# A change to a kernel

A Trainium2 kernel in raw Bass. Each change is traced through the code before it is run; then its result is given, and at the end why.

## The inputs

From the reference program:

~~~python
D_MODEL = 1024
BATCH = 1
SEQ = 1024
DEPTH = 1
DEC_BATCH = 8
DEC_SEQ = 4
PAST_LEN = 8192
PAGE_SIZE = 128
S5_WIDTH = D_MODEL // 4
S5_GROUP = 16
S5_GROUPS = S5_WIDTH // S5_GROUP
S5_STATE = 64
S5_DT_MIN = 1e-3
S5_DT_MAX = 1e-1
RW_WIDTH = D_MODEL // 2
RW_HEAD = 64
RW_HEADS = RW_WIDTH // RW_HEAD
RW_DECAY_LORA = 32
RW_AAA_LORA = 32
RW_GATE_LORA = 64
RW_COLS = 3 * RW_WIDTH + RW_DECAY_LORA + RW_AAA_LORA + RW_GATE_LORA
RW_SPLITS = (RW_WIDTH, 2 * RW_WIDTH, 3 * RW_WIDTH, 3 * RW_WIDTH + RW_DECAY_LORA,
             3 * RW_WIDTH + RW_DECAY_LORA + RW_AAA_LORA)
RW_GN_EPS = 1e-5 * RW_HEAD
HG_WIDTH = D_MODEL // 4
HG_HEAD = 64
HG_HEADS = HG_WIDTH // HG_HEAD
HG_CHUNK = 16
HG_GATE_FLOOR = 1e-30
N_BRANCH = 3
IN_COLS = S5_WIDTH + RW_COLS + 4 * HG_WIDTH + N_BRANCH * D_MODEL
D_FF = 256 * ((8 * D_MODEL // 3 + 255) // 256)
CONV_W = 3
RMS_EPS = 1e-6
F32 = jnp.float32
kernel_name = 'hybrid_s5_rwkv7_hgrn2_convffn_step'
~~~

The reference program's inputs, by name, type and shape:

~~~text
x_prompt: float32 [1, 1024, 1024]
x_sample: float32 [8, 4, 1024]
c_prompt: float32 [1, 1024]
c_sample: float32 [8, 1024]
state_s5: float32 [1, 8, 16, 64, 2]
state_rwkv_shift: float32 [1, 8, 1664]
state_rwkv: float32 [1, 8, 8, 64, 64]
state_hgrn: float32 [1, 8, 4, 64, 64]
state_ffn_conv: float32 [1, 8, 2, 5632]
w_ada: float32 [1, 1024, 6144]
b_ada: float32 [1, 6144]
g_mix: float32 [1, 1024]
g_ffn: float32 [1, 1024]
w_in: float32 [1, 1024, 6016]
s5_lambda_re: float32 [1, 16, 64]
s5_lambda_im: float32 [1, 16, 64]
s5_log_dt: float32 [1, 16]
s5_b_re: float32 [1, 16, 64, 16]
s5_b_im: float32 [1, 16, 64, 16]
s5_c_re: float32 [1, 16, 16, 64]
s5_c_im: float32 [1, 16, 16, 64]
s5_d: float32 [1, 256]
s5_w_glu: float32 [1, 256, 256]
s5_b_glu: float32 [1, 256]
rw_mu: float32 [1, 1664]
rw_w0: float32 [1, 512]
rw_w2: float32 [1, 32, 512]
rw_a0: float32 [1, 512]
rw_a2: float32 [1, 32, 512]
rw_g2: float32 [1, 64, 512]
rw_k_k: float32 [1, 512]
rw_k_a: float32 [1, 512]
rw_r_k: float32 [1, 8, 64]
rw_ln_w: float32 [1, 512]
rw_ln_b: float32 [1, 512]
hg_lb: float32 [1, 256]
hg_norm: float32 [1, 256]
w_lift_a: float32 [1, 256, 1024]
w_lift_b: float32 [1, 512, 1024]
w_lift_c: float32 [1, 256, 1024]
w_out: float32 [1, 1024, 1024]
w_up: float32 [1, 1024, 5632]
conv_w: float32 [1, 3, 5632]
conv_b: float32 [1, 5632]
w_down: float32 [1, 2816, 1024]
final_g: float32 [1024]
~~~

## The kernel

This version passes the check below. Parts that the changes do not touch are left out, as marked.

~~~python
import math
from contextlib import ExitStack
import concourse.bass as bass
from concourse import mybir
F32 = mybir.dt.float32
BF16 = mybir.dt.bfloat16
ALU = mybir.AluOpType
ACT = mybir.ActivationFunctionType
MUL, ADD, SUB, MAX = ALU.mult, ALU.add, ALU.subtract, ALU.max
P = 128
D = 1024
KT = D // P
# ... lines 13 to 15 left out
T = TP + TS
# ... lines 17 to 28 left out
RCH = 64
# ... lines 30 to 71 left out
def trunk(nc, I, O):
    ctx = ExitStack()
    def sb(name, shape, dt=F32):
        return ctx.enter_context(nc.sbuf_tensor(name, shape, dt))
    with ctx:
# ... lines 77 to 102 left out
        AR = 24220
        arena = sb("arena", [P, AR])
        def carve(off, *shape):
            n = math.prod(shape)
            assert off + n <= AR, (off, shape)
            a = arena[:, off:off + n]
# ... lines 109 to 112 left out
        ps = ctx.enter_context(nc.psum_tensor("ps", [P, 8, 512], F32))
        pb = [ps[:, i, :] for i in range(8)]
        sems = {}
        def sem(name):
            if name not in sems:
                sems[name] = ctx.enter_context(nc.semaphore(name))
            return sems[name]
# ... lines 120 to 181 left out
        X, XT = carve(16164, 16, RCH), carve(17188, 16, RCH)
        VB, Kt_ = carve(18212, 2, 2, 2, 4, RCH), carve(20260, 16, RCH)
        Yb, LT = carve(1065, 16, RCH), carve(3195, 16, RCH)
        LTm, Gm, Sb = carve(7332, 16, RCH), carve(8868, 16, RCH), carve(10404, 16, RCH)
        W0, U0, YT = Gm, Yb, LT
# ... lines 187 to 263 left out
        def odd_gate(i):
            return chunks[i][0] == "gate" and chunks[i][1] % 2 == 1
        def arrival(i):
            return "w_in2" if odd_gate(i) else f"w_in{i % 2}"
        def freed_by(i):
            k, c, _ = chunks[i]
            if k == "lora":
                return index[("gate", 2)]
            if k == "gate" and c < 2:
                return index[("hg", 0)]
            if k == "gate" and c != 4:
                return index[("gate", c - 2)]
            return i - 2
        loads = []
        total = {}
        for i, (k, c, _) in enumerate(chunks):
            total[arrival(i)] = total.get(arrival(i), 0) + 16 * len(wsrc(k, c))
            loads.append(total[arrival(i)])
        def wslot(i, off, n, cols):
            off += 2048 if odd_gate(i) else 0
            return W[:, i % 2, off:off + n * cols].rearrange("p (k c) -> p k c", k=n)
        def gcol(g):
            return slice(g * GW, (g + 1) * GW)
        def xrows(i):
            return P if i < 8 else TS
        def xsrc(i):
            return I["x_prompt"][0][P * i:P * (i + 1), :] if i < 8 else I["x_sample"].rearrange("n t d -> (n t) d")
        def xrow(i):
            return Y[0:P, i, 0:D] if i < 8 else xr[0:TS, 0, :]
        gst = Z[0][:, 0:T].rearrange("p (b t) -> p b t", b=3)
        gates = nc.dram_tensor("gates", [24, P, T], F32, kind="Internal").ap()
        xres = nc.dram_tensor("xres", [KT, P, T], F32, kind="Internal").ap()
        fine = fine.rearrange("p (r j t) -> p r j t", r=2, j=NJ)
        coarse = coarse.rearrange("p (r j t) -> p r j t", r=2, j=NJ)
        ctab, stab, mtab = (Y[:, 2:8, :].rearrange("p a b -> p (a b)")[:, NJ * M * i:NJ * M * (i + 1)] for i in range(3))
        res_t = sb("res_t", [P, TS])
        ldt = sb("ldt", [NJ, 2])
        pflag = sb("pflag", [P, 1])
        eps = sb("eps", [P, 1])
        flag = sb("flag", [P, 1])
        def level_at(j, l, s):
            return 10 * j + 2 * (l - 1) + s + 1
        def hg_group(n):
            return n // 6, n % 6
        def half_of(h):
# ... lines 309 to 314 stand in the diff
            return NC // 2 * (c % 2) + c // 2
        def pcol(c):
            return slice(RCH * pos(c), RCH * (pos(c) + 1))
        def lane(c):
            return 8 * (c // 8) + 4 * (c % 2) + c % 8 // 2
        def vb(c, kind):
            return VB[:, c // 8, c % 2, kind, c % 8 // 2, :]
        def col64(n):
            return slice(RCH * n, RCH * (n + 1))
        rs9 = hT[:, 0, 0:XQ]
        def in_two(x):
            return x.rearrange("p (g t) -> p g t", g=2)
        M11, M12, M21, M22 = (MG[:, 4 * a:4 * a + 4, HT * b:HT * (b + 1)] for a in range(2) for b in range(2))
        hflat = hT[:, :, :].rearrange("p a b -> p (a b)")
        MT2, MT3, MT1 = (four(hflat[:, 2112 * i:2112 * (i + 1)]) for i in range(3))
        MT4 = M12
        SM = [S124[0], [four(hflat[:, 6336 + 512 * i:6848 + 512 * i]) for i in range(3)]]
        part = [Yf[:, HT * i:HT * (i + 1)] for i in range(3)]
        def out_blocks(r):
            w = wslot(index[("out", r // 2)], 0, 8, 512)
            return [w[:, 4 * b:4 * b + 4, P * (2 * (r % 2) + a):P * (2 * (r % 2) + a + 1)]
                    for a in range(2) for b in range(2)]
        def out_product(r, x):
            return signals[index[("out", r // 2)]] + PRODUCTS * (r % 2) + x
        def blocks(r):
            w = wslot(index[("up", 2 * (r // 2))], 2048 * (r % 2), 8, 256)
            return [w[:, 4 * b:4 * b + 4, P * a:P * (a + 1)] for a in range(2) for b in range(2)]
        def product(r, x):
            return signals[index[("up", 2 * (r // 2))]] + PRODUCTS * (r % 2) + x
        def slots(r):
            return [2 * ((x - r) % 3) for x in range(3)]
        def corner(r, a, b):
            u = Uab[2 * (r % 2) + a]
            return in_two(u[:, 2 + HT * b:2 + HT * (b + 1)])
        def dec_of(u):
            return u[:, 2 + T:UL].rearrange("p (n t) -> p n t", t=LS + 2)
        def wide(b):
            return ps[:, b:b + 3, :].rearrange("p b t -> p (b t)")
        tiles = lambda x: x.rearrange("p (k c) -> p k c", c=HT)
        def down_in(half, a, b, k0, k1):
            K = down_k(half)
            return FFh[:, K * a + k0:K * a + k1, HT * b:HT * (b + 1)]
        def down_k(half):
            m0, m1 = HALVES[half]
            return (m1 - m0) // 2
# ... lines 360 to 399 left out
        def _(sp):
# ... lines 401 to 484 left out
            for u in range(3 * KT):
# ... lines 486 to 490 left out
                sp.dma_start(home, gates[KT * (u % 3) + u // 3]).then_inc(sem(f"sg_in{u % 3}"), 16)
# ... lines 492 to 538 left out
            def step(ins):
                done[0] += 1
                ins.then_inc(sem("pool_step"), 1)
                pool.wait_ge(sem("pool_step"), done[0])
# ... lines 543 to 671 left out
        def _(pe):
            readers = {}
            last_read = {}
            def take(*banks):
                for b in banks:
                    if b in last_read:
                        pe.wait_ge(sem(last_read[b][0]), last_read[b][1])
            def give(name, *banks):
                readers[name] = readers.get(name, 0) + 1
                for b in banks:
                    last_read[b] = (name, readers[name])
            def mm(out, lhsT, rhs, start=True, stop=True):
                return nc.tensor.matmul(out, lhsT, rhs, start=start, stop=stop, skip_group_check=True)
# ... lines 685 to 778 left out
            readers["xn_ready"] = KT - 1
# ... lines 780 to 920 left out
            def updates(t):
# ... lines 922 to 924 left out
                for c in range(NC):
                    for hh in range(2):
                        mm(wide(3)[half_of(hh), pcol(c)], Ktok[side(c, hh), pos(c), :], Vtok[side(c, hh), pos(c), :])
# ... lines 928 to 932 left out
            def outputs(t):
# ... lines 934 to 936 left out
                for c in range(NC):
                    for hh in range(2):
                        m = mm(wide(0)[half_of(hh), pcol(c)], Vtok[side(c, hh), pos(c), :], att[side(c, hh), pcol(c)],
# ... lines 940 to 1005 left out
            for j in range(4):
# ... lines 1007 to 1022 left out
                def gates(lo, hi):
                    for n in range(lo // KT, (hi - 1) // KT + 1):
                        gates_part(4 + 2 * j + n // 6, n % 6, max(lo - KT * n, 0), min(hi - KT * n, KT))
# ... lines 1026 to 1045 left out
                def both(bt):
                    for c in range(8 * bt, 8 * bt + 8):
                        for hh in range(2):
                            yield c, c % 2, c % 8 // 2, half_of(hh), side(c, hh)
                take(4, 5)
                for bt in range(2):
                    for c, par_, i, hp, sd in both(bt):
                        m = mm(pb[4 + par_][sd, col64(c // 2)], ARp[hp, c, 0, :], Bp[hp, c, :])
                m.then_inc(sem("la_done"), 1)
                give("la_ev", 4, 5)
                def with_a_r(src, bt, b):
                    take(b, b + 1)
                    for c, par_, i, hp, sd in both(bt):
                        m = mm(pb[b + par_][sd, P * i:P * (i + 1)], src[hp, c, :],
# ... lines 1060 to 1062 left out
                def values_b(bt):
                    take(0, 1)
                    for kind, src in ((0, Vp), (1, Bp)):
                        for c, par_, i, hp, sd in both(bt):
                            m = mm(pb[par_][sd, col64(4 * kind + i)], src[hp, c, :], idS[hp, :])
                    m.then_inc(sem("tk_done"), 1)
                    give("tk_ev", 0, 1)
                def x_turned(bt, b):
                    take(b, b + 1)
                    for c, par_, i, hp, sd in both(bt):
                        m = mm(pb[b + par_][hp, col64(i)], X[sd, pos(c), :], idS[sd, :])
                    m.then_inc(sem("tk_done"), 1)
                    give("tk_ev", b, b + 1)
                gates(0, 3)
                pe.wait_ge(sem("pads_ready"), 4 * j + 2)
                with_a_r(Bp, 0, 2)
                gates(3, 6)
                pe.wait_ge(sem("pads_ready"), 4 * j + 3)
                take(0, 1)
                for bt in range(2):
                    for c, par_, i, hp, sd in both(bt):
                        m = mm(pb[par_][sd, col64(c // 2)], Kp[hp, c, :], idS[hp, :])
                m.then_inc(sem("tk_done"), 1)
                give("tk_ev", 0, 1)
                gates(6, 8)
                with_a_r(Bp, 1, 4)
                gates(8, 11)
                pe.wait_ge(sem("la_ev"), 5 * j + 1)
                x_turned(0, 0)
                gates(11, 14)
                x_turned(1, 2)
                gates(14, 16)
                with_a_r(Kp, 0, 4)
                gates(16, 19)
                pe.wait_ge(sem("pads_ready"), 4 * j + 4)
                values_b(0)
                gates(19, 22)
                with_a_r(Kp, 1, 2)
                gates(22, 24)
                values_b(1)
                take(4, 5)
                for bt in range(2):
                    for c, par_, i, hp, sd in both(bt):
                        m = mm(pb[4 + bt][hp, col64(4 * par_ + i)], ARp[hp, c, 0, :], idS[hp, :])
                m.then_inc(sem("tk_done"), 1)
                give("tk_ev", 4, 5)
                def yy(l, s):
                    pe.wait_ge(sem("lt_ready"), level_at(j, l, s))
                    if l > 1:
                        pe.wait_ge(sem("zx_ev"), 8 * j + 2 * (l - 2) + s + 1)
                    take(2 * s, 2 * s + 1)
                    for c, par_, i, hp, sd in both(s):
                        m = mm(pb[2 * s + par_][hp, col64(i)], LT[sd, lane(c), :], X[sd, pos(c), :])
                    m.then_inc(sem("yy_done"), 1)
                    give("yy_ev", 2 * s, 2 * s + 1)
                def zt_ready(l, s):
                    pe.wait_ge(sem("yy_ev"), level_at(j, l, s))
                    if l == 1:
                        pe.wait_ge(sem("tk_ev"), 6 * j + 2 + s)
                    else:
                        pe.wait_ge(sem("zt_ev"), level_at(j, l - 1, s))
                def zx(l, s):
                    zt_ready(l, s)
                    take(2 * s, 2 * s + 1)
                    for c, par_, i, hp, sd in both(s):
                        m = mm(pb[2 * s + par_][sd, col64(4 + i)], XT[hp, lane(c), :], Yb[hp, lane(c), :])
                    m.then_inc(sem("zx_done"), 1)
                    give("zx_ev", 2 * s, 2 * s + 1)
                def xt_turned(l, s):
                    pe.wait_ge(sem("zx_ev"), 8 * j + 2 * (l - 1) + s + 1)
                    take(4, 5)
                    for c, par_, i, hp, sd in both(s):
                        m = mm(pb[4 + par_][hp, col64(4 * s + i)], X[sd, pos(c), :], idS[sd, :])
                    m.then_inc(sem("zt_done"), 1)
                    give("zt_ev", 4, 5)
                def zt(l, s):
                    zt_ready(l, s)
                    take(4 + s)
                    for c, par_, i, hp, sd in both(s):
                        m = mm(pb[4 + s][hp, col64(4 * par_ + i)], Yb[hp, lane(c), :], XT[hp, lane(c), :])
                    m.then_inc(sem("zt_done"), 1)
                    give("zt_ev", 4 + s)
                last = LEVELS - 1
                yy(1, 0)
                yy(1, 1)
                pe.wait_ge(sem("la_ev"), 5 * (j + 1))
                pe.wait_ge(sem("tk_ev"), 6 * j + 5)
                take(6, 7)
                for s in range(2):
                    for c, par_, i, hp, sd in both(s):
                        m = mm(pb[6 + par_][hp, col64(c // 2)], KA[sd, lane(c), 0, :], vb(c, 0)[sd, :])
                m.then_inc(sem("wy_done"), 1)
                give("wy_ev", 6, 7)
                for l in range(1, last):
                    for s in range(2):
                        zx(l, s)
                        k = 3 * KT + 3 * (2 * (l - 1) + s)
                        gates(k, k + 3)
                        yy(l + 1, s)
                        xt_turned(l, s)
                gates(48, 52)
                zt(last, 0)
                zt(last, 1)
                pe.wait_ge(sem("cs_ready"), 2)
                ada_rows(8 + j, 7)
                pe.wait_ge(sem("tk_ev"), 6 * (j + 1))
                for s in range(2):
# ... lines 1170 to 1194 stand in the diff
                m.then_inc(sem("gm_done"), 1)
                give("gm_ev", 0, 1)
                pe.wait_ge(sem("u0_ev"), j + 1)
                for s in range(2):
                    for c, par_, i, hp, sd in both(s):
                        m = mm(pb[4 + par_][hp, col64(c // 2)], vb(c, 1)[sd, :], U0[sd, pos(c), :], False, False)
                m.then_inc(sem("gm_done"), 1)
                readers["s_ready"] = 16 * j + 15
                give("s_ready", 4, 5)
                def quads(c):
                    for x in (c, c + 1):
                        for hh in range(2):
                            yield x, x % 2, half_of(hh), side(x, hh)
                def y_part(c):
                    for x, par_, hp, sd in quads(c):
                        mm(pb[2 + par_][hp, col64(x // 2)], vb(x, 0)[sd, :], KA[sd, lane(x), 1, :], c == 0, False)
                    for x, par_, hp, sd in quads(c):
                        m = mm(pb[2 + par_][hp, col64(x // 2)], U0[sd, pos(x), :], LA[sd, lane(x), 1, :], False, False)
                    return m
                def ar_part(s):
                    for c, par_, i, hp, sd in both(s):
                        m = mm(pb[par_][hp, col64(c // 2)], YT[sd, pos(c), :], LA[sd, lane(c), 1, :])
                    return m
                def y_carried(c):
                    return heads(lambda hp: mm(pb[2 + c % 2][hp, col64(c // 2)], Sb[hp, c - 1, :], ARp[hp, c, 1, :], False, True))
                gt1 = pb[1][:, 320:320 + P].rearrange("p (a t) -> p a t", a=2)
                take(2, 3)
                for c in range(0, 8, 2):
                    y_part(c)
                for c in range(1, 16):
                    par_, i = c % 2, c // 2
                    pe.wait_ge(sem("s_ready"), 16 * j + c)
                    if c == 1:
                        pe.wait_ge(sem("gm_ev"), j + 1)
                    heads(lambda hp: mm(pb[4 + par_][hp, col64(i)], Gm[hp, pos(c), :], Sb[hp, c - 1, :], False, True))\
                        .then_inc(sem("ds_done"), 1)
                    if c == 1:
                        y_part(8)
                        y_part(10)
                    elif c == 2:
                        y_part(12)
                        y_part(14).then_inc(sem("y_part"), 1)
                    elif c == 3:
                        take(0, 1)
                        ar_part(0)
                    elif c == 4:
                        ar_part(1).then_inc(sem("gm_done"), 1)
                        readers["ar_ready"] = 4 * j + 3
                        give("ar_ready", 0, 1)
# ... lines 1244 to 1250 stand in the diff
                            pe.wait_ge(sem("ar_ready"), 4 * (j + 1))
                        y_carried(2 * c - 17)
                        y_carried(2 * c - 16)
                    if c == 9:
                        take(0)
                        for x, src in enumerate((Vp, Bp, Kp)):
                            m = heads(lambda hp: mm(pb[0][hp, 64 * x:64 * x + 64], src[hp, 16, :], idS[hp, :]))
                        m.then_inc(sem("dec_done"), 1)
                        give("dec_copied", 0)
                    elif c == 10 or c == 11:
                        if c == 10:
                            take(1)
                        x, src = c - 10, (Bp, Kp)[c - 10]
                        heads(lambda hp: mm(pb[1][hp, P * x:P * (x + 1)], src[hp, 16, :],
                                            ARp[hp, 16, :, :].rearrange("p a b -> p (a b)")))
                        if c == 11:
                            heads(lambda hp: mm(pb[1][hp, 2 * P:2 * P + 64], ARp[hp, 16, 0, :], Bp[hp, 16, :]))\
                                .then_inc(sem("dec_done"), 1)
                            give("dec_made", 1)
                    elif c > 11:
                        for n in range(2 * c - 24, 2 * c - 22):
                            ts_ = slice(LS * n, LS * (n + 1))
                            m = heads(lambda hp: mm(gt1[hp, :, ts_], Sin[hp, n, :], ARp[hp, 16, :, ts_]))
                        if c == 15:
                            m.then_inc(sem("dec_done"), 1)
# ... lines 1276 to 1287 stand in the diff
                    mm(pb[0][hp, 0:64], GTs[hp, 0, :], idS[hp, :], True, False)
                    return mm(pb[0][hp, 0:64], dLK[hp, 1, 0, :], dT[hp, 0, :], False, True)
                heads(dg).then_inc(sem("dec_done"), 1)
                give("dec_copied", 0)
                pe.wait_ge(sem("dec_copied"), 3 * j + 2)
# ... lines 1293 to 1305 stand in the diff
                    mm(pb[5][hp, :], dT[hp, 1, :], Um[hp, :, :].rearrange("p a b -> p (a b)"), True, False)
                    return mm(pb[5][hp, :], dT[hp, 2, :], Vm[hp, :, :].rearrange("p a b -> p (a b)"), False, True)
                heads(dds).then_inc(sem("dds_done"), 1)
                give("dds_ev", 5)
                take(0)
                def dy(hp):
                    mm(pb[0][hp, 0:64], Ub[hp, :], dLK[hp, 0, 1, :], True, False)
# ... lines 1313 to 1319 stand in the diff
                    m = mm(pb[g][:, 0:GW], hones[:], Y[:, 2 + j, gcol(g)])
                m.then_inc(sem("sum_done"), 1)
                give("sum_ev", 0, 1, 2)
                gates(76, 84)
                pe.wait_ge(sem("ysq_ready"), j + 1)
                take(3, 4, 5)
                for g in range(G):
                    m = mm(pb[3 + g][:, 0:GW], hones[:], C2[:, gcol(g)])
                m.then_inc(sem("sum_done"), 1)
                give("sum_ev", 3, 4, 5)
                take(0, 1, 2)
                for g in range(G):
                    m = mm(pb[g][:, 0:GW], Lw[64:128, P * j:P * (j + 1)], Lx[64:128, gcol(g)])
                m.then_inc(sem("sum_done"), 1)
                give("sum_ev", 0, 1, 2)
                gates(84, 96)
                pe.wait_ge(sem("dds_ev"), j + 1)
                take(6)
                for n in range(NS):
                    m = heads(lambda hp: mm(pb[6][hp, 64 * n:64 * n + 64], Sout[hp, n, :], idS[hp, :]))
                m.then_inc(sem("so_done"), 1)
                give("rw_rows", 6)
                take(7)
                heads(lambda hp: mm(pb[7][hp, 0:64], Sb[hp, 15, :], idS[hp, :])).then_inc(sem("so_done"), 1)
                give("rw_rows", 7)
            def shift_rows(*parts):
                pe.wait_ge(sem("sho_ready"), RT)
                for b in parts:
                    take(6 + b % 2)
                    for q in range(4 if b < 3 else 1):
                        m = turn(pb[6 + b % 2][0:NSEQ, P * q:P * (q + 1)], shO[:, 4 * b + q, :])
                    m.then_inc(sem("sh_turned"), 1)
                    give("sh_rows", 6 + b % 2)
            for n in range(KT):
                i = index[("lift", n // 4)]
                if n % 4 == 0:
                    arrived(i)
                for br, (off, nk, y0) in enumerate(((0, 2, 0), (1024, 4, 2), (3072, 2, 6))):
                    b = 3 * ((3 * n + br + 1) % 2)
                    take(b, b + 1, b + 2)
                    w = wslot(i, off, nk, 512)
                    for g in range(G):
                        for k in range(nk):
                            m = mm(pb[b + g][:, 0:GW], w[:, k, P * (n % 4):P * (n % 4 + 1)], Y[:, y0 + k, gcol(g)],
                                   k == 0, k == nk - 1)
                    m.then_inc(sem("gemm_done"), 1)
# ... lines 1366 to 1415 left out
            readers["res_ev"] = 28
# ... lines 1417 to 1582 left out
        def _(act):
            done = [0]
            def step(ins):
                done[0] += 1
                ins.then_inc(sem("act_step"), 1)
                act.wait_ge(sem("act_step"), done[0])
            def copy(out, in_):
                return nc.scalar.activation(out, in_, ACT.Copy)
# ... lines 1591 to 1594 left out
            copy(cs32[:, :, 0:NSEQ], csT[:, :, :]).then_inc(sem("cs_ready"), 1)
# ... lines 1596 to 1601 left out
            def ada_copy(c, b):
# ... lines 1603 to 1606 left out
                copy(row, pb[b][:, :]).then_inc(sem("ada_ev"), 1)
# ... lines 1608 to 1636 left out
            nc.scalar.copy(V(1), V(0)).then_inc(sem("s5_fn"), 1)
# ... lines 1638 to 1676 left out
            for q, fn in enumerate((ACT.Silu, ACT.Sigmoid, ACT.Copy, ACT.Sigmoid)):
                if q == 2:
                    ring[0] += 2
                    for n in range(2 * NJ):
                        act.wait_ge(sem("e_done"), n + 1)
                        act.wait_ge(sem("ct_turned"), 4)
                        copy(SS[:, n % 2, n // 2, 1:M + 1], pb[6 + (n + 1) % 2][:, 0:M]).then_inc(sem("e_ev"), 1)
# ... lines 1684 to 1689 left out
            def save_gate(c, n, bank):
# ... lines 1691 to 1699 left out
                act.dma_start(gates[tile, :, gcol(g)], stage).then_inc(sem(f"gate_saved{u % 3}"), 16)
            def tokens(t, i, dst):
                act.wait_ge(sem("tok_done"), 2 * t + i + 1)
                copy(dst[:, :, :].rearrange("p c t -> p (c t)"), wide(0)[:, 0:TP + RCH]).then_inc(sem("tok_ev"), 1)
# ... lines 1704 to 1741 left out
            bank3 = lambda b: ps[:, b:b + 3, 0:GW]
            three = lambda x: x[:, 0:T].rearrange("p (g t) -> p g t", g=G)
            T1, T2, T3 = (z[:, 0:T] for z in Z[1:])
            for j in range(4):
# ... lines 1746 to 1751 left out
                rkv(1, 0, 1, 2)
                if j == 0:
                    act.wait_ge(sem("lora_mixed"), 2)
                    copy(cs32b[:, :, 0:NSEQ], csT[:, :, :]).then_inc(sem("cs_ready"), 1)
                act.wait_ge(sem("sum_done"), 7 * j + 1)
                nc.scalar.activation(three(WS), bank3(0), ACT.Sigmoid, bias=par("rw_w0", j)).then_inc(sem("lora_ev"), 1)
                act.wait_ge(sem("mixed"), 5 * j + 2)
                nc.scalar.activation(Y[:, 2 + j, :], KK, ACT.Square).then_inc(sem("ksq_ready"), 1)
                rkv(0, 0)
                act.wait_ge(sem("sum_done"), 7 * j + 2)
                nc.scalar.activation(three(AS), bank3(0), ACT.Sigmoid, bias=par("rw_a0", j)).then_inc(sem("lora_ev"), 1)
                act.wait_ge(sem("mixed"), 5 * j + 3)
                nc.scalar.activation(C2, CW, ACT.Exp, scale=-C_DECAY).then_inc(sem("decays"), 1)
                act.wait_ge(sem("decays"), 3 * j + 1)
                nc.scalar.activation(CW, CW, ACT.Exp, scale=C_DECAY).then_inc(sem("decays"), 1)
                nc.scalar.activation(WS, WS, ACT.Exp, scale=-C_DECAY).then_inc(sem("decays"), 1)
                rkv(0, 1)
                root(Y[:, 2 + j, :], 4 + 2 * j, 2.0 ** 30, False)
                rkv(0, 2)
                act.wait_ge(sem("sin_done"), j + 1)
                copy(Sin[:].rearrange("p a b -> p (a b)"), pb[6][:, :]).then_inc(sem("sin_ev"), 1)
                copy(X[:, :, :], idS[:, :].unsqueeze(1).to_broadcast([P, 16, RCH])).then_inc(sem("x_unit"), 1)
                rkv(2, 0, 1, 2)
                eight = lambda x, s: x[:, 8 * s:8 * s + 8, :].rearrange("p (a c) t -> p a (c t)", a=2)
                pairs = lambda b: ps[:, b:b + 2, :].rearrange("p b t -> p (b t)")
                def turned_out(n, dst, src):
                    act.wait_ge(sem("tk_done"), 6 * j + n)
                    copy(dst, src).then_inc(sem("tk_ev"), 1)
                turned_out(1, Kt_[:].rearrange("p c t -> p (c t)"), pairs(0))
                save(0)
                turned_out(2, eight(XT, 0), ps[:, 0:2, 0:256])
                turned_out(3, eight(XT, 1), ps[:, 2:4, 0:256])
                save(1)
                turned_out(4, VB[:, 0].rearrange("p a b c t -> p (a b c t)"), pairs(0))
                save(2)
                turned_out(5, VB[:, 1].rearrange("p a b c t -> p (a b c t)"), pairs(0))
                turned_out(6, LTm[:].rearrange("p c t -> p (c t)"), pairs(4))
                for l in range(1, LEVELS):
                    for s in range(2):
                        act.wait_ge(sem("yy_done"), level_at(j, l, s))
                        copy(eight(Yb, s), ps[:, 2 * s:2 * s + 2, 0:256]).then_inc(sem("yy_ev"), 1)
                    if l == 1:
                        act.wait_ge(sem("wy_done"), 3 * j + 1)
                        copy(W0[:].rearrange("p c t -> p (c t)"), ps[:, 6:8, :].rearrange("p b t -> p (b t)"))\
                            .then_inc(sem("wy_ev"), 1)
                    if l > 2:
# ... lines 1798 to 1804 stand in the diff
                act.wait_ge(sem("dec_done"), 7 * j + 1)
                copy(dT[:].rearrange("p a b -> p (a b)"), pb[0][:, 0:192]).then_inc(sem("dec_copied"), 1)
                act.wait_ge(sem("dec_done"), 7 * j + 4)
                copy(dYb, pb[5][:, 0:64]).then_inc(sem("dec_copied"), 1)
                act.wait_ge(sem("dec_done"), 7 * j + 5)
                copy(dLTm, pb[0][:, 0:64]).then_inc(sem("dec_copied"), 1)
                save(7)
                save(8)
                act.wait_ge(sem("centred"), j + 1)
                nc.scalar.activation(C2, C1, ACT.Square).then_inc(sem("ysq_ready"), 1)
                save(9)
                root(Kc, 5 + 2 * j)
                save(10)
                save(11)
                act.wait_ge(sem("rw_done"), j + 1)
                act.wait_ge(sem("so_done"), 2 * (j + 1))
                copy(SO[:, 0:8, :].rearrange("p a b -> p (a b)"), pb[6][:, :]).then_inc(sem("rw_rows"), 1)
                copy(SO[:, 8, :], pb[7][:, 0:64]).then_inc(sem("rw_rows"), 1)
            for b in range(4):
                act.wait_ge(sem("sh_turned"), b + 1)
                n = 512 if b < 3 else P
                copy(shrow2[0:NSEQ, 512 * b:512 * b + n], pb[6 + b % 2][0:NSEQ, 0:n]).then_inc(sem("sh_rows"), 1)
            for k in range(3):
                act.wait_ge(sem(f"gate_saved{k}"), 16 * 24)
            for r in range(4):
                x, y, z = slots(r)
                act.wait_ge(sem("gemm_done"), out_product(r, 1))
                if r:
                    act.wait_ge(sem("res_ev"), 7 * r)
                copy(in_two(part[0]), ps[:, x:x + 2, 0:HG]).then_inc(sem("p12_ev"), 1)
            nc.scalar.preload_act_table_set("natural_log_exp_and_others")
            halves = (slice(0, HT), slice(HT, T))
            def square(dst, k, half):
                nc.scalar.activation(dst[:, halves[half]], xT[:, k, halves[half]], ACT.Square).then_inc(sem("ysq_ready"), 1)
            def half_root(half):
                act.wait_ge(sem("sq_done"), 2 + half)
                b = 4 + 2 * half
                step(nc.scalar.activation(in_two(rstd2[:, halves[half]]), ps[:, b:b + 2, 0:HG], ACT.Ln,
                                          scale=1.0 / D, bias=eps[:]))
                nc.scalar.activation(rstd2[:, halves[half]], rstd2[:, halves[half]], ACT.Exp, scale=-0.5)\
                    .then_inc(sem("rs_ready"), 1)
            act.wait_ge(sem("acc_ready"), 2)
            square(rstd2, KT - 1, 0)
            act.wait_ge(sem("acc_ready"), 3)
            square(rstd2, KT - 1, 1)
            half_root(0)
# ... lines 1851 to 1854 left out
            for a, cols in enumerate((slice(0, HT), slice(HT, TP))):
                for k in range(KT):
                    if a and k == 4:
                        x, y, z = slots(0)
                        act.wait_ge(sem("gemm_done"), product(0, 1))
                        copy(corner(0, 0, 1), ps[:, x:x + 2, 0:HG]).then_inc(sem("p12_ev"), 1)
# ... lines 1861 to 1863 left out
            def rows_out(n):
# ... lines 1865 to 1867 left out
                copy(cvr[0:18, n % 2, :], pb[7][0:18, :]).then_inc(sem("conv_rows"), 1)
            def decode_rows(r):
# ... lines 1870 to 1872 left out
                for a in range(2):
                    u = Uab[2 * s + a]
                    src = 2 * s + a
                    copy(dec_of(u)[:, :, 0:2], pb[6][:, 16 * src:16 * src + 16].rearrange("p (n r) -> p n r", r=2))
                    copy(dec_of(u)[:, :, 2:], u[:, 2 + TP:2 + T].rearrange("p (n t) -> p n t", t=LS))\
                        .then_inc(sem("u_in"), 1)
                act.wait_ge(sem("u_in"), 2 * (r + 1))
            def state_rows(r):
# ... lines 1881 to 1883 left out
                for a in range(2):
                    u = Uab[2 * s + a]
                    src = 2 * s + a
                    copy(cob[:, src, 0:2], u[:, TP:TP + 2])
                    copy(cob[:, src, 2:18].rearrange("p (n r) -> p n r", r=2), dec_of(u)[:, :, 4:6])\
# ... lines 1889 to 1895 left out
            for half, (m0, m1) in enumerate(HALVES):
                for r in range(m0, m1):
# ... lines 1898 to 1901 left out
                    if r:
# ... lines 1903 to 1905 left out
                        copy(corner(r, 0, 1), ps[:, x:x + 2, 0:HG]).then_inc(sem("p12_ev"), 1)
# ... lines 1907 to 1911 left out
                    copy(corner(r, 0, 0), ps[:, x:x + 2, 0:HG]).then_inc(sem("p12_ev"), 1)
# ... lines 1913 to 1916 left out
                for c in range(4):
# ... lines 1918 to 1920 left out
                    copy(in_two(down_part(half)[0]), ps[:, x:x + 2, 0:HG]).then_inc(sem("p12_ev"), 1)
# ... lines 1922 to 1938 left out
        def _(dve):
            counts = {}
            v = nc.vector
            def step(ins, name="dve_step"):
                counts[name] = counts.get(name, 0) + 1
                ins.then_inc(sem(name), 1)
                dve.wait_ge(sem(name), counts[name])
            bank3 = lambda b: ps[:, b:b + 3, 0:GW]
# ... lines 1947 to 1979 left out
            for k in range(KT):
                step(tt(in_two(hT[:, k, 0:TP]), in_two(xT[:, k, 0:TP]), ps[:, 2:4, :], MUL), "xn_ready")
# ... lines 1982 to 2236 left out
            def carried(t):
# ... lines 2238 to 2243 left out
                step(v.tensor_copy(Sc[:, 0, :], u[:, pos(0)]))
                for c in range(1, NC):
                    step(stt(Sc[:, c, :], Sc[:, c - 1, :], E6[:, c:c + 1], u[:, pos(c)], MUL, ADD),
# ... lines 2247 to 2311 left out
            for j in range(4):
# ... lines 2313 to 2334 left out
                step(v.tensor_copy(PC[:, 16:16 + NS], chunked(C2)[1][:, :, LS - 1]))
                dve.wait_ge(sem("rs_ready"), 4 + 2 * j)
                step(stt(KK, KK, 2.0 ** 15, Y[:, 2 + j, :], MUL, MUL))
                for o, a, b in zip(pads(pc(0)), chunked(KK), chunked(WS)):
                    step(stt(o, a, -1.0, b, MUL, MUL))
                step(tt(AS, KK, AS, MUL))
                for o, a, b in zip(pads(Bp), chunked(AS), chunked(CW)):
                    step(tt(o, a, b, MUL))
                for _ in range(3):
                    step(v.memset(flag[:], 0.0), "pads_ready")
                step(stt(Rc, Rc, par("rw_r_k", j), Kc, MUL, MUL), "rk_ready")
                dve.wait_ge(sem("sum_done"), 7 * j + 4)
                step(v.tensor_copy(three(T2), bank3(0)), "sum_ev")
                dve.wait_ge(sem("x_unit"), j + 1)
                dve.wait_ge(sem("la_done"), 5 * j + 1)
                step(v.copy_predicated(X[:, :, :], m_l0[:].bitcast(words).unsqueeze(1).to_broadcast([P, 16, RCH]),
                                       ps[:, 4:6, :].rearrange("p b (c t) -> p (b c) t", t=RCH)), "la_ev")
                def masked(x, dst, bt, b):
                    dve.wait_ge(sem("la_done"), 5 * j + x)
                    step(tt(dst[:, 8 * bt:8 * bt + 8].rearrange("p c a t -> p c (a t)"),
                            ps[:, b:b + 2, :].rearrange("p b (c t) -> p (b c) t", t=P),
                            m_ar[:].rearrange("p a t -> p (a t)").unsqueeze(1).to_broadcast([P, 8, P]), MUL), "la_ev")
                masked(2, LA, 0, 2)
                masked(3, LA, 1, 4)
                dve.wait_ge(sem("z_ev"), z_at(3))
                dve.wait_ge(sem("sin_ev"), j + 1)
                mix(Z[3], 8 + j, Z[1][:, 0:T], pads(Vp), "mixed")
                step(v.memset(flag[:], 0.0), "pads_ready")
                masked(4, KA, 0, 4)
                masked(5, KA, 1, 2)
                for a, b in zip(chunked(T2), pads(Vp)):
                    step(tt(a, a, b, MUL))
                last = LEVELS - 1
                for l in range(1, LEVELS):
                    for s in range(2):
                        if l < last:
                            dve.wait_ge(sem("zx_done"), 8 * j + 2 * (l - 1) + s + 1)
                            x = X[:].rearrange("p (a s c) t -> p s a (c t)", a=2, s=2)[:, s]
                            step(tt(x, ps[:, 2 * s:2 * s + 2, 256:512], x, ADD), "zx_ev")
                        dve.wait_ge(sem("zt_done"), level_at(j, l, s))
                        xt = XT[:, 8 * s:8 * s + 8, :]
                        if l < last:
                            step(v.tensor_copy(xt.rearrange("p (a c) t -> p a (c t)", a=2),
                                               ps[:, 4:6, 256 * s:256 * s + 256]), "zt_ev")
                        else:
# ... lines 2380 to 2386 stand in the diff
                def carry(c):
                    step(v.tensor_scalar(Sb[:, c, :], pb[4 + c % 2][:, col64(c // 2)], PC[:, c:c + 1], None, MUL), "s_ready")
                dve.wait_ge(sem("gm_done"), 3 * j + 2)
                carry(0)
                for c in range(1, 16):
                    dve.wait_ge(sem("ds_done"), 15 * j + c)
                    carry(c)
                    if 5 <= c < 9:
                        par_, u = c % 2, (c - 5) // 2
                        if c == 5:
                            dve.wait_ge(sem("gm_done"), 3 * j + 3)
                        r = ARp[:, 8 * u + par_:8 * u + 8:2, 1, :]
                        step(tt(r, pb[par_][:, 256 * u:256 * u + 256].rearrange("p (c t) -> p c t", t=RCH), r, ADD), "ar_ready")
                dve.wait_ge(sem("dec_done"), 7 * j + 3)
                lk = pb[1][:, 0:256].rearrange("p (x a t) -> p x a t", x=2, a=2)
                step(tt(dLK[:], lk, m_ard[:].unsqueeze(1).to_broadcast([P, 2, 2, RCH]), MUL))
                step(tt(dX, pb[1][:, 256:320], m_l0[:], MUL))
                step(tt(dX, dX, idS[:], ADD))
                step(tt(dXT, dLK[:, 0, 0, :], m_lt[:, 0, :], MUL))
                step(tt(dXT, dXT, idS[:], ADD))
                step(tt(dLT, dLK[:, 0, 0, :], m_lt[:, 1, :], MUL), "dec_made")
                step(v.tensor_copy(GTs[:, :, 0:TS], pb[1][:, 320:320 + P].rearrange("p (a t) -> p a t", a=2)[:, :, 0:TS]), "dec_made")
                dve.wait_ge(sem("ry_done"), 2 * j + 1)
                y = Y[:, 2 + j, :]
                for par_ in range(2):
                    step(v.tensor_copy(y[:, 0:TP].rearrange("p (c a t) -> p a c t", a=2, t=RCH)[:, par_],
                                       pb[2 + par_].rearrange("p (c t) -> p c t", t=RCH)), "ry_ev" if par_ else "dve_step")
                seqs = m4[:, :].unsqueeze(2).to_broadcast([P, NS, RCH])
                over = lambda x: x.unsqueeze(1).to_broadcast([P, NS, RCH])
                dve.wait_ge(sem("dec_copied"), 3 * j + 1)
                step(tt(Vm[:], over(dT[:, 0, :]), seqs, MUL))
                dve.wait_ge(sem("dec_done"), 7 * j + 6)
                step(tt(dXT, pb[1][:, 0:64], dXT, ADD), "dec_made")
                dve.wait_ge(sem("dec_done"), 7 * j + 7)
                step(v.tensor_copy(Ub, pb[4][:, 0:64]))
                step(tt(Um[:], over(Ub), seqs, MUL))
                step(v.memset(flag[:], 0.0), "dec_made")
                dve.wait_ge(sem("dds_done"), j + 1)
                f8 = lambda x: x.rearrange("p c t -> p (c t)")
                step(tt(f8(Sout[:]), pb[5], f8(Sin[:]), ADD))
                step(tt(Sout[:], Sout[:], PC[:, 16:16 + NS].unsqueeze(2).to_broadcast([P, 8, RCH]), MUL), "dds_ev")
                dve.wait_ge(sem("ry_done"), 2 * (j + 1))
                y = Y[:, 2 + j, :]
                step(tt(y[:, TP:T], pb[0][:, 0:TS], GTs[:, 1, 0:TS], ADD), "ry_ev")
                dve.wait_ge(sem("sum_done"), 7 * j + 5)
# ... lines 2432 to 2505 left out
            def combined(r, x, out, a, b, op):
                dve.wait_ge(sem("gemm_done"), product(r, x))
                step(tt(out, a, ps[:, b:b + 2, 0:HG], op), "comb")
# ... lines 2509 to 2517 left out
            for r in range(4):
                x, y, z = (ps[:, b:b + 2, 0:HG] for b in slots(r))
# ... lines 2520 to 2563 left out
            def down_pair(half, c):
                K, m1 = down_k(half), HALVES[half][1]
                x, y, z = (ps[:, b:b + 2, 0:HG] for b in slots(m1 + c))
# ... lines 2567 to 2662 left out
    I = dict(zip(_INS, args[:len(_INS)]))
# ... lines 2664 to 2693 left out
~~~

## The check

Each version is built for the chip and then run in the instruction-level simulator with its race detector on. The run must end, and the outputs must be finite and agree with the reference within bounds. A version can fail by a data race, a semaphore race, a deadlock, NaN or inf, wrong values, a read of memory that it has not written, or a refusal by the build. The simulator fills memory that was never written with NaN and refuses most reads of bytes that still belong to an earlier tile.

## Change 1, to the kernel above

~~~diff
--- before.py
+++ after.py
@@ -309,6 +309,14 @@
             return slice(64 * h, 64 * h + 64)
         def low_half(h):
             return slice(64 * h, 64 * h + TS)
+        def yu_bank(c):
+            return 2 * (c % 2) + c // 8
+        def lw_pair(c, hp):
+            gap = 8868 + RCH * pos(c) - (7332 + RCH * lane(c))
+            a = 7332 + RCH * lane(c)
+            return arena[hp, a:a + 2 * gap].rearrange("p (x t) -> p x t", x=2)[:, :, 0:RCH]
+        def yu(x):
+            return ps[:, 0:4, :].rearrange("p b t -> p (b t)").rearrange("p (u x t) -> p u x t", x=2, t=RCH)[:, :, x, :]
         def side(c, h):
             return half_of(h if c % 2 == 0 else 1 - h)
         def pos(c):
@@ -1170,25 +1178,21 @@
                     pe.wait_ge(sem("zt_ev"), level_at(j, last, s))
                     if s == 0:
                         take(0, 1)
-                    for c, par_, i, hp, sd in both(s):
-                        m = mm(pb[par_][sd, col64(c // 2)], XT[hp, lane(c), :], LTm[hp, lane(c), :])
-                    if s:
-                        m.then_inc(sem("wy_done"), 1)
-                        give("wy_ev", 0, 1)
-                    else:
+                    if s == 0:
                         take(2, 3)
                         pe.wait_ge(sem("wy_ev"), 2 * j + 1)
                     for c, par_, i, hp, sd in both(s):
-                        m = mm(pb[2 + par_][sd, col64(c // 2)], XT[hp, lane(c), :], W0[hp, pos(c), :])
-                m.then_inc(sem("wy_done"), 1)
-                give("u0_ev", 2, 3)
+                        m = mm(pb[yu_bank(c)][sd, P * i:P * (i + 1)], XT[hp, lane(c), :], lw_pair(c, hp))
+                m.then_inc(sem("wy_done"), 2)
+                give("wy_ev")
+                give("u0_ev", 0, 1, 2, 3)
                 take(4, 5)
                 for s in range(2):
                     for c, par_, i, hp, sd in both(s):
                         mm(pb[4 + par_][hp, col64(c // 2)], Kt_[sd, pos(c), :], vb(c, 0)[sd, :], c < 2, False)
                 pe.wait_ge(sem("wy_ev"), 2 * (j + 1))
                 take(0, 1)
-                gates(52, 54)
+                gates(52, 56)
                 for s in range(2):
                     for c, par_, i, hp, sd in both(s):
                         m = mm(pb[par_][hp, col64(c // 2)], YT[sd, pos(c), :], vb(c, 1)[sd, :])
@@ -1244,7 +1248,7 @@
                     elif c == 5:
                         ada_cols(8 + j, 7)
                     elif c < 9:
-                        gates(48 + c, 49 + c if c < 8 else 58)
+                        gates(50 + c, 51 + c if c < 8 else 60)
                     else:
                         if c == 9:
                             pe.wait_ge(sem("y_part"), j + 1)
@@ -1276,12 +1280,12 @@
                             give("dec_made", 1)
                 y_carried(15).then_inc(sem("ry_done"), 1)
                 give("ry_ev", 2, 3)
-                gates(58, 60)
+                gates(60, 62)
                 pe.wait_ge(sem("dec_made"), 4 * j + 1)
                 take(5)
                 heads(lambda hp: mm(pb[5][hp, 0:64], dLT[hp, :], dX[hp, :])).then_inc(sem("dec_done"), 1)
                 give("dec_copied", 5)
-                gates(60, 62)
+                gates(62, 64)
                 pe.wait_ge(sem("dec_made"), 4 * j + 2)
                 take(0)
                 def dg(hp):
@@ -1293,13 +1297,13 @@
                 take(1)
                 heads(lambda hp: mm(pb[1][hp, 0:64], dYb[hp, :], dXT[hp, :])).then_inc(sem("dec_done"), 1)
                 give("dec_made", 1)
-                gates(62, 64)
+                gates(64, 66)
                 pe.wait_ge(sem("dec_made"), 4 * j + 3)
                 pe.wait_ge(sem("dec_copied"), 3 * j + 3)
                 take(4)
                 heads(lambda hp: mm(pb[4][hp, 0:64], dXT[hp, :], dLTm[hp, :])).then_inc(sem("dec_done"), 1)
                 give("dec_made", 4)
-                gates(64, 66)
+                gates(66, 68)
                 pe.wait_ge(sem("dec_made"), 4 * j + 4)
                 take(5)
                 def dds(hp):
@@ -1313,7 +1317,7 @@
                     return mm(pb[0][hp, 0:64], dT[hp, 0, :], dLK[hp, 1, 1, :], False, True)
                 heads(dy).then_inc(sem("ry_done"), 1)
                 give("ry_ev", 0)
-                gates(66, 76)
+                gates(68, 76)
                 pe.wait_ge(sem("ry_ev"), 2 * (j + 1))
                 take(0, 1, 2)
                 for g in range(G):
@@ -1798,7 +1802,7 @@
                         save(l)
                 ada_copy(8 + j, 7)
                 act.wait_ge(sem("wy_done"), 3 * j + 2)
-                copy(YT[:].rearrange("p c t -> p (c t)"), ps[:, 0:2, :].rearrange("p b t -> p (b t)"))\
+                copy(YT[:], yu(0))\
                     .then_inc(sem("wy_ev"), 1)
                 ada_mod(8 + j, 7)
                 save(6)
@@ -2380,7 +2384,7 @@
                             xt = xt.rearrange("p c t -> p (c t)")
                             step(tt(xt, pb[4 + s], xt, ADD), "zt_ev")
                 dve.wait_ge(sem("wy_done"), 3 * (j + 1))
-                step(v.tensor_copy(U0[:].rearrange("p c t -> p (c t)"), ps[:, 2:4, :].rearrange("p b t -> p (b t)")), "u0_ev")
+                step(v.tensor_copy(U0[:], yu(1)), "u0_ev")
                 dve.wait_ge(sem("gm_done"), 3 * j + 1)
                 step(tt(Gm[:], ps[:, 0:2, :].rearrange("p b (c t) -> p (b c) t", t=RCH),
                         idS[:, :].unsqueeze(1).to_broadcast([P, 16, RCH]), ADD), "gm_ev")
~~~

### Trace

1. Hunks in diff order.
   - Helpers: `yu_bank`, `lw_pair` (arena view over LTm and W0) and `yu` (strided view of PSUM banks 0 to 3).
   - PE block: the YT and U0 products, formerly banks 0,1 and banks 2,3, become one 128-column matmul per chunk and head over banks 0..3. `wy_done` gets one increment of 2. `give("wy_ev")` names no bank, and `give("u0_ev", 0, 1, 2, 3)` names four. `gates(52, 54)` becomes `gates(52, 56)`.
   - Scan loop: `gates(50 + c, ...)`. Later gate ranges move by 2, ending in `gates(68, 76)`.
   - ScalarE: YT is copied from `yu(0)`.
   - VectorE: U0 is copied from `yu(1)`.

2. Does `lw_pair` address the right words? LTm starts at 7332 and W0 (= Gm) at 8868. With 16 chunks, pos(c) = 8*(c%2) + c//2 and lane(c) = 8*(c//8) + 4*(c%2) + c%8//2.
   - c=0: a=7332, gap=1536, second half at 8868. Correct.
   - c=1: lane 4, pos 8, a=7588, gap=1792, second half at 9380 = 8868+512. Correct.
   - c=8: lane 8, pos 4, a=7844, gap=1280, second half at 9124 = 8868+256. Correct.
   - c=15: lane 15, pos 15, a=8292, gap=1536, second half at 9828 = 8868+960. The slice ends at 11364, below 24220.

   The gap always exceeds 64, so slicing `0:RCH` is valid. Partitions come from `arena[hp, ...]`, dim 0 alone.

3. Is the matmul operand legal? The moving operand is [64, 2, 64], or 128 columns, and the output is 128 contiguous fp32 columns in one bank. `P * i` with i = 0..3 fills 512 columns, one bank. The element counts agree. Whether the builder also demands equal dimension structure is not printed; the count and hardware pattern show no conflict.

4. Do producer and reader layouts agree? In `yu`, u = 4*bank + i.
   - c=0: bank 0, i=0, u=0 = pos 0.
   - c=1: bank 2, u=8 = pos 8.
   - c=8: bank 1, i=0, u=4 = pos 4.
   - c=15: bank 3, i=3, u=15 = pos 15.

   Half x=0 is the LTm product, giving YT. Half x=1 is the W0 product, giving U0. Both destinations are indexed by `pos(c)` in their later readers. Values are right.

5. Are the sources ready? At s=0 PE does `take(0, 1)`, `take(2, 3)` and `pe.wait_ge(sem("wy_ev"), 2 * j + 1)`, so W0 is written. `tk_ev` at 6*(j+1), just before the loop, covers LTm. `zt_ev` covers XT for each s. The start flag is True on every product and nothing accumulates across them, so the bank-wide clearing of written bits loses no sum.

6. Do row tiles collide? For even c the two heads go to the same-numbered output halves; for odd c they are swapped. Within one bank the two heads write different partition halves. A row-0 tile in one column half of a bank is not followed there by a row-64 tile, since each bank holds chunks of only one parity. This closes.

7. `wy_done` by hand. j=0: W0's product makes 1. The merged block jumps it to 3. ScalarE waits for 1 and then 2, VectorE for 3. j=3: 10, then 12; waits 10, 11, 12. No wait is unreachable, and PE is the only visible incrementer. The Trainium skill says compute semaphores increment by 1; that leaves a small doubt over a 2, though nothing printed refuses it.

8. Bank reuse. PE waits `wy_ev` at 2*(j+1), then `take(0, 1)` waits `u0_ev` at j+1. Both readers of banks 0,1 are finished before the Gm product overwrites them. Banks 2,3 are next written in `y_part`, after `take(2, 3)` and the same `wy_ev` wait. The empty `give` keeps the count and loses no order here.

9. SBUF overwrites. U0 reuses Yb and YT reuses LT. Their last PE readers, `zt` and `yy`, precede the merged product in PE order, and matmuls complete in order. Gm is written by VectorE only after `gm_done`, after the W0 reads. These close.

10. Gate ranges: 52-56, then c=6 gives 56-57, c=7 gives 57-58 and c=8 gives 58-60. Then 60-62, 62-64, 64-66, 66-68 and 68-76 follow. No unit is lost or repeated. Tile 6 (48..55) now ends before the scan, and tile 7 begins at c=6, after `ada_cols(8 + j, 7)` at c=5. ScalarE runs `ada_mod` before `save(6)`, and neither needs tile 7. Tile 8 starts at 64, after `save(6)` can run without a later PE step. The banks and semaphores inside `gates_part` and `ada_cols` are left out, so a shared counter cannot be excluded, but no cycle shows.

11. Can two engines be in banks 0..3 together? The ScalarE lines are `act.wait_ge(sem("wy_done"), 3 * j + 2)` and `copy(YT[:], yu(0))`. VectorE waits `dve.wait_ge(sem("wy_done"), 3 * (j + 1))` and runs `step(v.tensor_copy(U0[:], yu(1)), "u0_ev")`. For j=0 the single increment from 1 to 3 releases both. Each copy crosses all 128 partitions and walks u = 0..15 through banks 0, 1, 2, 3. The words are disjoint (columns 0..63 against 64..127 of each 128), but the banks and quadrants are identical.

12. Does any other wait order them? VectorE has no wait on `wy_ev` between its last XT update and the U0 copy. ScalarE has none on `u0_ev`. PE's waits on both come afterwards. Formerly ScalarE read banks 0,1 and VectorE banks 2,3, so the same overlap in time was harmless. The Trainium skill's PSUM page states that two engines in one bank and quadrant collide even when both read and at disjoint columns, with wrong data and an error. Since both are released by one increment, near-simultaneous starts are the natural schedule unless ScalarE or VectorE arrives late.

13. Weighing. Addressing, layout, counts and reuse all hold. The first fault met is the unordered ScalarE/VectorE pair on banks 0..3 in j=0, a PSUM bank conflict. The doubt is whether the race detector counts two reads; if it does not, values are right and the version would pass. The increment of 2 and the 3-D moving operand rank below. The forecast is a bank conflict, with a pass a serious alternative.

Verdict before the run: it fails with a data race (chance of passing: 47 in 100).

### Result

The version failed with a data race.

~~~text
PsumBankConflict: PSUM bank conflict (core 0): Activation READ(ps) and the earlier DVE READ(ps) both use PSUM bank 0, partitions 0-31, and nothing orders them: the earlier instruction is DVE instruction #490 and engine Activation is only synchronized with DVE instructions through #489.
Prior Instruction I-15127 : DVE TensorCopy wait:S[wy_done]>=3 out=[dt.float32@arena_set+1065:[[24220, 128], [1, 1024]]] in=[dt.float32@ps_set+64:[[4096, 128], [128, 16], [1, 64]]]  update:S[u0_ev]++1
Current Instruction I-12919 : ACT Activation wait:S[wy_done]>=2 out=[dt.float32@arena_set+3195:[[24220, 128], [1, 1024]]] in=[dt.float32@ps_set:[[4096, 128], [128, 16], [1, 64]], 0, 1, 0] func=ActivationFunctionType.Copy  update:S[wy_ev]++1
~~~

## Trying a fix

Steps 11 and 12 found this: the single rise of `wy_done` to 3 releases Activation I-12919 (wait 2) and DVE I-15127 (wait 3), both reading bank 0, partitions 0-31. VectorE needs a `wy_ev` wait before its U0 copy; PE's later waits stay sufficient.

~~~diff
--- before.py
+++ after.py
@@ -2385,4 +2385,5 @@
                             step(tt(xt, pb[4 + s], xt, ADD), "zt_ev")
                 dve.wait_ge(sem("wy_done"), 3 * (j + 1))
+                dve.wait_ge(sem("wy_ev"), 2 * (j + 1))
                 step(v.tensor_copy(U0[:], yu(1)), "u0_ev")
                 dve.wait_ge(sem("gm_done"), 3 * j + 1)
~~~

ScalarE raises `wy_ev` twice per j, at the W0 copy and the YT copy, so a count of 2 * (j + 1) puts the U0 read after the YT read in all four banks. The YT copy needs nothing that VectorE does after U0, so no cycle shows. PE already waits for both readers before rewriting the banks. The remaining risk is a hidden fault in the left-out gate or ada code. Chance of passing: 86 in 100.

The patched version passed the check.

The run confirms that the race is gone and that no second fault lay behind it in the simulator; the patched version was not run on a chip. The patch cures the fault: each YT read of banks 0 to 3 now ends before the U0 read starts. It keeps the merged product and all the gate moves, and gives up the overlap of the two copies that separate banks had allowed.

## Why change 1 failed

Before the change the banks protected these lines: ScalarE read YT from banks 0 and 1, VectorE read U0 from banks 2 and 3, so no order between the copies was needed. The deciding rule is in the Trainium skill's PSUM page: a ScalarE read and a VectorE read in one bank and quadrant collide, disjoint columns included, with mostly wrong data. A chip would be harmed whenever the two copies are there at the same time (not run).

The trace in hindsight. The forecast of a data race was right. Step 11 decided it, by following one increment to both waits and both copies to the same four banks, and step 12 found no other order. The result settles the doubt in step 13: the checker does count two reads. The `wy_done` increment of 2 doubted in step 7 and the two-part moving operand of step 3 both remain in the patched version, so the build and simulator accept them. Step 10 rested on the left-out bodies of `gates_part` and `ada_cols`, and step 8 assumed that `gates` does not write banks 2,3.

To carry over. When a change interleaves two results in the same PSUM banks and no wait orders the two engines that evacuate them, whether one increment or several release them, compare the banks and quadrants each engine reads rather than the words; ScalarE and VectorE reads need different banks (or quadrants) or an ordering wait.
